# A change to a kernel

A Trainium2 kernel in Tile for eight cores. Each change is traced through the code before it is run; then its result is given, and at the end why.

## The inputs

From the reference program:

~~~python
D_MODEL = 1024
BATCH = 1
SEQ = 256
DEPTH = 2
GRID_W = 64
CTX_LEN = 256
N_EVEN = (DEPTH + 1) // 2
N_ODD = DEPTH // 2
N_MOD = 9
D_FF = 2816
EPS = 1e-6
CONV_DIM = D_MODEL // 2
CONV_WIDTH = 31
CONV_PAD = (CONV_WIDTH - 1) // 2
HEAD_DIM = 64
ATT_HEADS = 8
ATT_KV_HEADS = 2
ATT_GROUP = ATT_HEADS // ATT_KV_HEADS
ATT_DIM = ATT_HEADS * HEAD_DIM
KV_DIM = ATT_KV_HEADS * HEAD_DIM
WINDOW = 128
BLOCK = 128
ROPE_BASE = 10000.0
ROPE_FREQS = HEAD_DIM // 4
Q_OFF = 2 * CONV_DIM
K_OFF = Q_OFF + ATT_DIM
V_OFF = K_OFF + KV_DIM
EVEN_IN = V_OFF + KV_DIM
EVEN_MIX = CONV_DIM + ATT_DIM
ML_HEADS = 4
ML_HEAD_DIM = D_MODEL // ML_HEADS
ML_DIM = ML_HEADS * ML_HEAD_DIM
ML_CHUNK = 128
ODD_IN = 4 * ML_DIM + 4 * ML_HEADS
FORGET_BIAS = 3.0
kernel_name = "hybrid_conv_swa_mlstm_dit_prefix"
_drawn_inputs = setup_float32
def setup_float32(seed: int = 0) -> dict:
    key = jax.random.key(0)
    ks = iter(jax.random.split(key, 32))
    f32 = jnp.float32
    D = D_MODEL
    def nrm(shape, s):
        return jax.random.normal(next(ks), shape, f32) * s
    def gain(shape):
        return 1.0 + nrm(shape, 0.02)
    gate_offset = jnp.tile(jnp.repeat(jnp.array([0.0, FORGET_BIAS], f32), ML_HEADS), 2)
    return {
        "x": nrm((BATCH, SEQ, D), 1.0),
        "c": nrm((BATCH, D), 1.0),
        "ctx": nrm((BATCH, CTX_LEN, D), 1.0),
        "c_ctx": nrm((D,), 1.0),
        "mod_w": nrm((DEPTH, D, N_MOD * D), 0.5 * D ** -0.5),
        "mod_b": nrm((DEPTH, N_MOD * D), 0.02),
        "ffn1_norm": gain((DEPTH, D)),
        "ffn1_w_gu": nrm((DEPTH, D, 2 * D_FF), D ** -0.5),
        "ffn1_w_d": nrm((DEPTH, D_FF, D), D_FF ** -0.5),
        "mix_norm": gain((DEPTH, D)),
        "ffn2_norm": gain((DEPTH, D)),
        "ffn2_w_gu": nrm((DEPTH, D, 2 * D_FF), D ** -0.5),
        "ffn2_w_d": nrm((DEPTH, D_FF, D), D_FF ** -0.5),
        "ev_w_in": nrm((N_EVEN, D, EVEN_IN), D ** -0.5),
        "ev_conv_w": nrm((N_EVEN, CONV_WIDTH, CONV_DIM), CONV_WIDTH ** -0.5),
        "ev_conv_b": nrm((N_EVEN, CONV_DIM), 0.02),
        "ev_conv_ln_g": gain((N_EVEN, CONV_DIM)),
        "ev_conv_ln_b": nrm((N_EVEN, CONV_DIM), 0.02),
        "ev_sink": nrm((N_EVEN, ATT_HEADS), 0.5),
        "ev_w_out": nrm((N_EVEN, EVEN_MIX, D), EVEN_MIX ** -0.5),
        "od_w_in": nrm((N_ODD, D, ODD_IN), D ** -0.5),
        "od_b_gate": gate_offset[None] + nrm((N_ODD, 4 * ML_HEADS), 0.3),
        "od_norm_g": gain((N_ODD, ML_DIM)),
        "od_w_out": nrm((N_ODD, ML_DIM, D), ML_DIM ** -0.5),
        "final_norm": gain((D,)),
    }
def setup_float32(seed=0):
    import zlib
    import numpy as np
    out = dict(_drawn_inputs(seed))
    spreads = {}
    factors = {'ffn1_norm': 8.0,
     'mix_norm': 6.194,
     'ffn2_norm': 8.0,
     'ev_conv_b': 29.833,
     'ev_conv_ln_g': 52.407,
     'ev_conv_ln_b': 48.128,
     'ev_sink': 8.0,
     'od_norm_g': 64.0,
     'final_norm': 8.192}
    for name, (base, spread) in spreads.items():
        noise = np.random.default_rng([zlib.crc32(name.encode()), seed]).standard_normal(out[name].shape)
        drawn = base * np.exp(spread * noise) if base else spread * noise
        out[name] = __import__('jax').numpy.asarray(drawn.astype(out[name].dtype))
    for name, factor in factors.items():
        out[name] = (out[name] * factor).astype(out[name].dtype)
    return out
def setup_inputs():
    return {k: jnp.asarray(v).astype(jnp.bfloat16) for k, v in setup_float32(0).items()}
~~~

## The kernel

This version passes the check below. Parts that the changes do not touch are left out, as marked.

~~~python
import numpy as np
import ml_dtypes
from concourse import mybir
import concourse.bass as bass
BF, HF, F32, U16 = mybir.dt.bfloat16, mybir.dt.float16, mybir.dt.float32, mybir.dt.uint16
AF = mybir.ActivationFunctionType
ALU = mybir.AluOpType
AX = mybir.AxisListType
PSUM = bass.MemoryType.PSUM
NEG = -1e30
EPS = 1e-6
R8 = ("core_a", "core_b", "hbm")
R4 = ("core_a", "core_b")
MJ = (128, 128, 96)
# ... lines 15 to 23 left out
def _tables():
# ... lines 25 to 31 left out
    C = np.zeros((128, 256), np.float32)
# ... lines 33 to 38 left out
        C[p], S[p] = np.cos(ang) * sc, sgn * np.sin(ang) * sc
# ... lines 40 to 53 left out
def kernel(tc, ins, outs):
    import contextlib
    nc = tc.nc
    PE, V, A, G, SP = nc.tensor, nc.vector, nc.scalar, nc.gpsimd, nc.sync
# ... lines 58 to 63 left out
    groups = [list(range(8))]
    ST = ("C", "L")
    VI = {"L": 0, "C": 1}
    with contextlib.ExitStack() as es:
        W = es.enter_context(tc.sbuf_pool(name="w", bufs=1))
# ... lines 69 to 75 left out
        def ps(tag, shape, dt=F32):
            uid[0] += 1
            return P.tile(shape, dt, name=f"{LB[0]}_{uid[0]}", tag=tag)
        def tmp(tag, shape, dt=F32, bufs=None):
            uid[0] += 1
            kw = {} if bufs is None else {"bufs": bufs}
            return T.tile(shape, dt, name=f"{LB[0]}t{uid[0]}", tag=tag, **kw)
        def sh(tag, shape, dt=F32):
            return tmp(tag, shape, dt, bufs=1)
        def keep(name, shape, dt=F32):
            return K.tile(shape, dt, name=name)
# ... lines 87 to 90 left out
        identb = keep("identb", [128, 128], BF)
# ... lines 92 to 97 left out
        A.dma_start(out=craw[0:8, :], in_=ins["c"].rearrange("o (k p) -> (o k) p", p=128))
        A.dma_start(out=craw[8:16, :], in_=ins["c_ctx"].rearrange("(k p) -> k p", p=128))
        A.dma_start(out=identb[:], in_=eye_d[:])
        A.dma_start(out=xraw["C"][:], in_=ins["ctx"][0].rearrange("(b p) d -> p b d", p=128))
        A.dma_start(out=rowsA[18:20, :], in_=ins["ffn1_norm"][:, :])
        A.dma_start(out=xraw["L"][:], in_=ins["x"][0].rearrange("(b p) d -> p b d", p=128))
# ... lines 104 to 144 left out
        def load_ffn(l, f, depth=None):
            load_gate(l, f, depth)
            load_gu(l, f, 1, depth)
            load_down(l, f, depth)
# ... lines 149 to 155 left out
        wrow = keep("wrow", [32, 128], BF)
        sinkb = keep("sinkb", [128, 1], BF)
        wgt = W.tile([128, 8, 128], BF, name="wgt")
        wgs = W.tile([128, 8, 16], BF, name="wgs")
        wdo = W.tile([128, 2, 1024], BF, name="wdo")
        mlm = keep("mlm", [128, 2, 2, 128], BF)
        od = {}
        def load_rows():
# ... lines 164 to 171 left out
            ld(sinkb[:], ins["ev_sink"][0:1, 0:1].to_broadcast([128, 1]))
# ... lines 173 to 184 left out
        def load_od():
            odw = od["w"] = W.tile([128, 8, 4, 256], BF, name="odw", tag="big")
# ... lines 187 to 192 left out
        def load_wdo():
            for j in range(2):
                ld(wdo[:, j, :], ins["od_w_out"][0, j * 128:j * 128 + 128, :], D1)
        load_mod(1)
        ld(rowsA[0:18, :], ins["mod_b"].rearrange("l (c r n) -> (l c) r n", c=9, r=8)[:, bass.ds(spid, 1), :].rearrange("a r n -> a (r n)"))
        load_mod(0)
        load_gate(0, 1)
        identh = keep("identh", [128, 128], HF)
        V.tensor_copy(identh[:], identb[:])
        ident = identh[:]
        perm, ropeC, ropeS = tabh[:, 0:128], tabh[:, 128:384], tabh[:, 384:640]
        mB, mA = tabb[:, 0:256], tabb[:, 128:384]
        ones = keep("ones", [128, 128], BF)
        V.memset(ones[:], 1.0)
        wz = keep("wz", [128, 512], BF)
        V.memset(wz[:], 0.0)
        onesf = keep("onesf", [128, 512], F32)
        V.memset(onesf[:], 1.0)
        mhalf = keep("mhalf", [128, 2], F32)
        V.memset(mhalf[:], -0.5)
        zt = {(s, i): X.tile([128, 8, 264], U16, name=f"z{s}{i}") for s in ST for i in range(2)}
        yt = {(s, i): X.tile([128, 8, 256], HF, name=f"y{s}{i}") for s in ST for i in range(2)}
# ... lines 215 to 221 stand in the diff
        def pp(l, st):
            return (l * 3 + st) % 2
        def zb(s, l, st):
            return zt[s, pp(l, st)][:].bitcast(HF)
        def zss(s, l, st):
            return zt[s, pp(l, st)][:, :, 258:262].bitcast(F32)
        def yb(s, l, st):
            return yt[s, pp(l, st)]
        def send(dst, src, **kw):
            sem = cc.sems[semi[0]]
            semi[0] += 1
            inc = cc.remote_dma_broadcast_einops(dst, src, remote_sem=sem, **kw)
            cc.wait_inc(sem, inc, acquire=[dst])
        vp = V.partition_id()
        sc = keep("sc", [128, 8, 2], HF)
        pc = ps("m", [128, 16], BF)
        PE.transpose(pc[:], craw[:], identb[0:16, 0:16])
        A.activation(sc[:], pc[:].rearrange("p (v k) -> p k v", v=2), AF.Silu)
        colA, colB = keep("colA", [128, 32], F32), keep("colB", [128, 32], F32)
        x = {}
        def load_x(s):
            p = ps("u", [128, 256], BF)
            for b in range(2):
                PE.transpose(p[:, b * 128:b * 128 + 128], xraw[s][:, b, :], identb[:])
            x[s] = tmp(f"x{s}", [128, 256])
            V.tensor_copy(x[s][:], p[:])
        def first_cols():
            p = ps("m", [128, 32], BF)
            PE.transpose(p[:], rowsA[:], identb[0:32, 0:32])
            V.tensor_copy(colA[:], p[:])
        mods = {l: keep(f"mods{l}", [128, 9, 2], F32) for l in range(2)}
        amod = {}
        GC = {(0, 0): 18, (1, 0): 19}
        def gain_col(l, st):
# ... lines 256 to 258 left out
            return colB[:, o:o + 1]
        def mod_gain(l, st):
            a = keep(f"am{l}{st}", [128, 2], F32)
            V.tensor_scalar(a[:], mods[l][:, 3 * st + 1, :], 1.0, gain_col(l, st), op0=ALU.add, op1=ALU.mult)
            amod[l, st] = a
        def mod_first(cs):
            for c in cs:
                p = ps("m", [128, 2])
# ... lines 267 to 275 left out
        def mod_slab(l, lo=0, hi=None):
# ... lines 277 to 288 left out
            send(mbuf[l][:], mp[:].rearrange("p n v -> p (n v)"), repeat="R p f -> S p R f")
        def mod_take(l):
# ... lines 291 to 293 left out
            m = mods[l][:, c0:9, :]
            V.tensor_copy(m, view[:, :, bass.ds(vp, 1), :].rearrange("p c d v -> p c (d v)"))
            V.tensor_tensor(m, m, colA[:, l * 9 + c0:l * 9 + 9].unsqueeze(2).to_broadcast([128, n, 2]), op=ALU.add)
            for st in range(3):
# ... lines 298 to 300 left out
                if st != 1:
                    V.tensor_scalar(mods[l][:, 3 * st + 2, :], mods[l][:, 3 * st + 2, :], 0.5, None, op0=ALU.mult)
        ident2 = keep("ident2", [128, 64], BF)
        dum = keep("dum", [128, 1], F32)
        sinkc = keep("sinkc", [128, 1], F32)
        lnh = keep("lnh", [128, 2], F32)
        wconv = W.tile([128, 16, 64], BF, name="wconv")
        def late_cols():
            p = ps("m", [128, 32], BF)
            PE.transpose(p[:], rowsB[:], identb[0:32, 0:32])
            V.tensor_copy(colB[:], p[:])
            V.tensor_copy(sinkc[:], sinkb[:])
            V.tensor_scalar(lnh[:], colB[:, 8:10], 0.5, None, op0=ALU.mult)
        def conv_weights():
            p = ps("m", [128, 32], BF)
            PE.transpose(p[:, 0:31], wrow[0:31, :], identb[0:31, 0:31])
            wh = keep("wh", [128, 16], BF)
            V.memset(wh[:], 0.0)
            V.tensor_scalar(wh[0:64, :], p[0:64, 0:31:2], 0.5, None, op0=ALU.mult)
            V.tensor_scalar(wh[64:128, 0:15], p[64:128, 1:31:2], 0.5, None, op0=ALU.mult)
            wh_[0] = wh
        wh_ = [None]
        def conv_diag(part):
            i = slice(part * 8, part * 8 + 8)
            V.tensor_tensor(wconv[:, i], ident2[:].unsqueeze(1).to_broadcast([128, 8, 64]),
                            wh_[0][:, i].unsqueeze(2).to_broadcast([128, 8, 64]), op=ALU.mult)
        zpt, sqt = {}, {}
        last = [None]
        def pub_a(s, l, st):
# ... lines 330 to 338 stand in the diff
            for b in range(2):
                PE.matmul(pr[:, b:b + 1], lhsT=sq[:, b * 128:b * 128 + 128], rhs=ones[:, 0:1], start=True, stop=True)
            last[0] = V.tensor_scalar(zp[:, 258:262].bitcast(F32), pr[:], 1.0 / 1024, EPS / 8, op0=ALU.mult, op1=ALU.add)
            send(zt[s, pp(l, st)][:, :, 0:SW], zp[:, 0:SW], repeat="R p f -> S p R f")
        rt = {}
        def row_bc(cols, dst_ps, m):
            for b in range(2):
                PE.matmul(dst_ps[:, b * 128:b * 128 + 128], lhsT=cols[:, b:b + 1].to_broadcast([128, m]), rhs=ident, start=True, stop=True)
        def rstd_a(s, l, st):
            ms, rs = tmp("ms", [128, 2]), tmp("rs", [128, 2], HF)
            V.reduce_sum(ms[:], zss(s, l, st).rearrange("p r b -> p b r"), axis=AX.X)
            G.tensor_tensor(rs[:], ms[:], mhalf[:], op=ALU.pow)
            rt[s] = rs
        def rstd_b(s, dt=F32):
            p = ps("m", [128, 256])
            row_bc(rt[s], p, 128)
            r = tmp("rstd" if dt == F32 else "rstd16", [128, 256], dt)
            A.copy(r[:], p[:])
            rt[s] = r
        def reduce_y(s, l, st):
            y = yb(s, l, st)
            p = ps("m", [128, 256])
            if (l, st) == (1, 1):
                for b in range(2):
                    for h in range(4):
                        PE.matmul(p[:, b * 128:b * 128 + 128], lhsT=ident, rhs=y[:, 2 * h + b, 0:128], start=h == 0, stop=h == 3)
            else:
                for r in range(8):
                    PE.matmul(p[:], lhsT=ident, rhs=y[:, r, :], start=r == 0, stop=r == 7)
            xn = tmp(f"x{s}", [128, 256])
            v = VI[s]
            last[0] = V.scalar_tensor_tensor(xn[:], p[:], mods[l][:, 3 * st + 2, v:v + 1], x[s][:], op0=ALU.mult, op1=ALU.add)
            x[s] = xn
        def evac_y(yp, eng, py, dp=None):
            dp = eng if dp is None else dp
            if eng % 2 == 0:
                A.copy(yp[:, 2 * dp:2 * dp + 2, :], py[:])
            else:
                V.tensor_copy(yp[:, 2 * dp:2 * dp + 2, :], py[:])
        def ffn(s, l, st, halves=False, mids=()):
# ... lines 379 to 382 left out
            def gate_tile(j):
                m = MJ[j]
                pg = ps("g", [128, 257])
# ... lines 386 to 394 left out
                tg = tmp("tg", [128, 256])
# ... lines 396 to 412 left out
            if halves:
                pys = [ps(t, [128, 4, 128]) for t in ("y", "y", "g", "u")]
                yph = [tmp("yp", [128, 8, 128], HF) for _ in range(2)]
                for h in range(2):
                    tk = slice(h * 128, h * 128 + 128)
                    for js in ((0, 1), (2,)):
                        for q in range(2):
                            for e in range(4):
                                dd = q * 4 + e
                                for j in js:
                                    m = MJ[j]
                                    PE.matmul(pys[2 * h + q][:, e, :], lhsT=d[0:m, j, dd * 128:dd * 128 + 128], rhs=hs[j][0:m, tk], start=e == 0 and j == 0, stop=j == 2 and e == 3)
                    A.copy(yph[h][:, 0:4, :], pys[2 * h][:])
                    V.tensor_copy(yph[h][:, 4:8, :], pys[2 * h + 1][:])
                    send(yb(s, l, st)[:, :, tk], yph[h][:], rearrange="R p S f -> S p R f")
                return
            yp = tmp("yp", [128, 8, 256], HF)
            def mm(py, dp, e, j, **kw):
                m, dd = MJ[j], dp * 2 + e
                PE.matmul(py[:, e, :], lhsT=d[0:m, j, dd * 128:dd * 128 + 128], rhs=hs[j][0:m, :], **kw)
            pys = [ps(t, [128, 2, 256]) for t in ("y", "y", "g")]
            for dp in range(3):
                for e in range(2):
                    for j in range(2):
                        mm(pys[dp], dp, e, j, start=e == 0 and j == 0, stop=False)
            yield
            for dp in range(3):
                for e in range(2):
                    mm(pys[dp], dp, e, 2, start=False, stop=e == 1)
                evac_y(yp, dp, pys[dp])
            yield
            py = ps("u", [128, 2, 256])
            for e in range(2):
                for j in range(3):
                    mm(py, 3, e, j, start=j == 0, stop=j == 2)
            evac_y(yp, 3, py)
            yield
            send(yb(s, l, st)[:], yp[:], rearrange="R p S f -> S p R f")
        ev = {s: {} for s in ST}
        def ev_prep():
            for h in range(2):
                V.tensor_copy(ident2[h * 64:h * 64 + 64, :], identb[h * 64:h * 64 + 64, h * 64:h * 64 + 64])
            for s in ST:
                up = ev[s]["up"] = keep(f"up{s}", [128, 288], HF)
                V.memset(up[:], 0.0)
        def exp_set():
            A.activation(dum[:], mhalf[:, 0:1], AF.Exp)
        def silu_set():
            A.activation(dum[:], mhalf[:, 0:1], AF.Silu)
        def ev_mm(s, name):
            z, e = zb(s, 0, 1), ev[s]
            w, m, tag = {"vg": (wvg, 128, "g"), "qk": (wqk, 128, "u"), "v": (wv, 64, "g")}[name]
            p = e[name] = ps(tag, [m, 257])
            for k in range(8):
                PE.matmul(p[:], lhsT=w[:, k, :], rhs=z[:, k, 0:257], start=k == 0, stop=k == 7)
        def ev_vg(s):
            e = ev[s]
            e["a"] = keep(f"a{s}", [128, 256], HF)
            pa = e["vg"]
            ba, bh = tmp("ba", [128, 1]), tmp("bh", [128, 1])
            V.tensor_copy(ba[:], pa[:, 256:257])
            V.tensor_scalar(bh[:], pa[:, 256:257], 0.5, None, op0=ALU.mult)
            tv = sh("s11", [128, 256])
            last[0] = V.tensor_tensor(tv[:], pa[:, 0:256], rt[s][:], op=ALU.mult)
            th, tb = sh("th", [64, 256]), sh("tb", [64, 256])
            A.activation(th[:], tv[64:128, :], AF.Tanh, scale=0.5, bias=bh[64:128, :])
            A.activation(tb[:], tv[0:64, :], AF.Identity, bias=ba[0:64, :])
            e["th"], e["tb"] = th, tb
        def ev_u(s, h=None):
            e = ev[s]
            if h != 1:
                V.scalar_tensor_tensor(e["up"][0:64, 15:271], e["th"][:], 1.0, e["tb"][:], op0=ALU.add, op1=ALU.mult)
            if h != 0:
                V.scalar_tensor_tensor(e["up"][64:128, 14:270], e["th"][:], 1.0, e["tb"][:], op0=ALU.add, op1=ALU.mult)
        def ev_qk(s):
# ... lines 488 to 491 left out
            bq, tq = tmp("bq", [128, 1]), sh("s12", [128, 256])
            V.tensor_copy(bq[:], pb[:, 256:257])
            V.tensor_tensor(tq[:], pb[:, 0:256], rt[s][:], op=ALU.mult)
            if s == "C":
                V.tensor_scalar(q[:], tq[0:64, :], bq[0:64, :], 0.125, op0=ALU.add, op1=ALU.mult)
                A.activation(k_[:], tq[64:128, :], AF.Identity, bias=bq[64:128, :])
            else:
                qk = e["qks"] = sh("qk", [128, 256], HF)
                A.activation(qk[:], tq[:], AF.Identity, bias=bq[:])
        def ev_rope():
            e = ev["L"]
            qk = e["qks"]
            pr = ps("u", [128, 256])
            PE.matmul(pr[:], lhsT=perm, rhs=qk[:], start=True, stop=True)
            t1, t2 = sh("s8", [128, 256], HF), sh("s9", [128, 256], F32)
            V.tensor_tensor(t1[:], qk[:], ropeC, op=ALU.mult)
            V.tensor_tensor(t2[:], pr[:], ropeS, op=ALU.mult)
            V.tensor_tensor(e["q"][:], t1[0:64, :], t2[0:64, :], op=ALU.add)
            V.tensor_tensor(e["k"][:], t1[64:128, :], t2[64:128, :], op=ALU.add)
        def ev_v(s):
            e = ev[s]
            pv = e["v"]
            bv, tv, vt = tmp("bv", [64, 1]), sh("s10", [64, 256]), sh("vt", [64, 256], HF)
# ... lines 515 to 547 left out
        def ev_ln_a(s):
# ... lines 549 to 555 left out
            rs = tmp("rs", [128, 2], HF)
            G.tensor_tensor(rs[:], mq[:], mhalf[:], op=ALU.pow)
            e["ln"] = (nm, rs)
        def ev_ln_b(s):
            e = ev[s]
            nm, rs = e["ln"]
            pl = ps("y", [64, 2, 256])
            row_bc(nm, pl[:, 0, :], 64)
            row_bc(rs, pl[:, 1, :], 64)
            dd = sh("s10", [64, 256])
# ... lines 566 to 604 left out
        def ev_trans(s, b):
            e = ev[s]
            nb = 4 if s == "L" else 2
            pt = ps("u" if s == "L" else "g", [128, nb, 128], HF)
            for kb in range(nb):
                PE.transpose(pt[:, kb, :], e["pn"][b][:, kb * 128:kb * 128 + 128], ident)
            if b and s == "C":
                A.copy(e["PT"][:, :, b * 128:b * 128 + 128], pt[:])
            else:
                V.tensor_copy(e["PT"][:, :, b * 128:b * 128 + 128], pt[:])
        def ev_av(s):
            e = ev[s]
            nb = 4 if s == "L" else 2
            po = ps("y", [64, 256])
            for kb in range(nb):
                vv = e["v"][:, kb, :] if kb < 2 else ev["C"]["v"][:, kb - 2, :]
                PE.matmul(po[:], lhsT=vv, rhs=e["PT"][:, kb, :], start=kb == 0, stop=kb == nb - 1)
            (A.copy if s == "C" else V.tensor_copy)(e["a"][64:128, :], po[:])
        def ev_out(s):
            a = ev[s]["a"]
            yp = tmp("yp", [128, 8, 256], HF)
            for dp in range(4):
                py = ps("yygu"[dp], [128, 2, 256])
                for e in range(2):
                    dd = dp * 2 + e
                    PE.matmul(py[:, e, :], lhsT=weo[:, dd * 128:dd * 128 + 128], rhs=a[:], start=True, stop=True)
                evac_y(yp, 1 if dp == 1 else 0, py, dp)
                yield
            send(yb(s, 0, 1)[:], yp[:], rearrange="R p S f -> S p R f")
        kT = keep("kT", [128, 2, 512], HF)
        vT = keep("vT", [128, 4, 260], HF)
        Gr = keep("Gr", [65, 512], F32)
        gr = keep("gr", [65, 512], F32)
        Mr = keep("Mr", [65, 256], F32)
        gn = sh("s14", [65, 512])
        mC = keep("mC", [65, 2], F32)
        own = keep("own", [65, 128], F32)
        ownh, oneh = keep("ownh", [128, 128], HF), keep("oneh", [128, 128], HF)
        qT = keep("qT", [128, 2, 128], HF)
        zq = keep("zq", [128, 8, 132], HF)
        rq = keep("rq", [128, 128], F32)
        oth = keep("oth", [128, 2, 128], F32)
        gc = keep("gc", [128, 2, 4], F32)
        flr = keep("flr", [128, 2], F32)
        Dt = {d: keep(f"Dt{d}", [128, 4, 128], HF) for d in range(2)}
        def od_prep():
            G.memset(wgt[:], 0.0)
            G.memset(vT[:, :, 256:257], 1.0)
            G.memset(ownh[:], 0.0)
            G.memset(oneh[:], 1.0)
            od["spr"], od["irw"] = sh("s2", [65, 512]), sh("s4", [65, 512])
            for t in (od["spr"], od["irw"]):
                G.memset(t[:], 0.0)
        def od_prep2():
# ... lines 659 to 674 stand in the diff
                    else:
# ... lines 676 to 682 stand in the diff
            rng = slice(o, o + 256)
            pg = od[s, "gates"]
            bg, nb = tmp("ba", [128, 1]), tmp("bh", [128, 1])
            tg = sh("s11", [128, 256])
            V.tensor_tensor(bg[:], pg[:, 256:257], colB[:, 10:11], op=ALU.add)
            V.tensor_tensor(tg[:], pg[:, 0:256], rt[s][:], op=ALU.mult)
# ... lines 689 to 696 stand in the diff
            o = 0 if s == "C" else 256
            pk = od[s, f"k{c}"]
            bk, tk = tmp("bq", [128, 1]), tmp("tg", [128, 256])
            V.tensor_copy(bk[:], pk[:, 256:257])
            V.tensor_tensor(tk[:], pk[:, 0:256], rt[s][:], op=ALU.mult)
            A.activation(kT[:, c, o:o + 256], tk[:], AF.Identity, bias=bk[:])
        def od_v(s, c):
            pv = od[s, f"v{c}"]
# ... lines 705 to 711 stand in the diff
            for c in range(2):
# ... lines 713 to 719 stand in the diff
            V.tensor_copy(zq[:, :, 0:128], z[:, :, bass.ds(vb * 128, 128)])
            V.tensor_copy(zq[:, :, 128:129], z[:, :, 256:257])
        def od_rq():
# ... lines 723 to 740 stand in the diff
            end = Gr[:, 255:256]
            V.tensor_tensor_scan(Gr[:, r], onesf[0:65, r], spr[:, r], 0.0, op0=ALU.mult, op1=ALU.add)
            V.scalar_tensor_tensor(gr[:, r], Gr[:, r], end, irw[:, r], op0=ALU.subtract, op1=ALU.add)
            V.reduce_max(mC[:, 0:1], gr[:, r], axis=AX.X)
            V.tensor_scalar(mC[:, 1:2], end, -1.0, mC[:, 0:1], op0=ALU.mult, op1=ALU.max)
            G.tensor_copy(gn[0:1, r], gr[0:1, r])
            G.tensor_copy(gn[64:65, r], gr[64:65, r][:, ::-1])
        def od_scan_l():
            spr, irw = od["spr"], od["irw"]
            r = slice(256, 512)
            V.tensor_tensor_scan(Gr[:, r], onesf[0:65, r], spr[:, r], 0.0, op0=ALU.mult, op1=ALU.add)
# ... lines 752 to 761 stand in the diff
                else:
                    m, g_ = Mr[64:65, bass.ds(128 - vb * 128, 128)][:, ::-1], Gr[64:65, bass.ds(384 - vb * 128, 128)][:, ::-1]
                V.tensor_scalar(ownh[p:p + 1, :], m, -1.0, None, op0=ALU.mult)
                V.scalar_tensor_tensor(ownh[p + 32:p + 33, :], m, -1.0, ownh[p:p + 1, :], op0=ALU.mult, op1=ALU.subtract)
                V.tensor_tensor(own[p:p + 1, :], g_, m, op=ALU.subtract)
        pmt = {}
        def decay_mask():
            for d in range(2):
                pm = pmt[d] = ps("g", [128, 3, 128])
                PE.matmul(pm[:, 1:3, :], lhsT=identb[:], rhs=mlm[:, d, :, :], start=True, stop=False)
        def decay_g():
            pp_ = od["pg"] = []
            for d in range(2):
                r = 64 * d
                p = ps("m", [128, 4])
# ... lines 777 to 779 left out
        def decay_c():
            for d in range(2):
                V.tensor_copy(gc[:, d, :], od["pg"][d][:])
        def decay_b(d):
# ... lines 784 to 786 left out
            PE.matmul(pm[:, 1:3, :], lhsT=oneh[r:r + 33, :], rhs=ownh[r:r + 33, :].unsqueeze(1).to_broadcast([33, 2, 128]), start=False, stop=True)
            pf = ps("m", [128, 1])
            PE.matmul(pf[:], lhsT=own[r:r + 1, :], rhs=onesf[r:r + 1, 0:1], start=True, stop=True)
            for b in range(4):
                A.activation(Dt[d][:, b, :], pm[:, 0 if b < 2 else b - 1, :], AF.Exp, bias=gc[:, d, b:b + 1])
            A.activation(flr[:, d:d + 1], pf[:], AF.Exp)
        def od_scores():
            pS = od["pS"] = ps("u", [128, 4, 128])
            for b in range(4):
                for c in range(2):
                    PE.matmul(pS[:, b, :], lhsT=kT[:, c, b * 128:b * 128 + 128], rhs=qT[:, c, :], start=c == 0, stop=c == 1)
        def od_pw(d):
# ... lines 799 to 849 stand in the diff
            p = ps(tag, [128, 512])
            for i in range(n):
                PE.matmul(p[:], lhsT=ones[:], rhs=wz[:], start=True, stop=True)
        def drive(name, gen, inserts=None):
            inserts = dict(inserts or {})
            i = 0
            LB[0] = name
            for _ in gen:
                i += 1
                for j in sorted(inserts):
                    if j <= i:
                        for n, f in inserts.pop(j):
                            LB[0] = n
                            f()
                LB[0] = name
            for j in sorted(inserts):
                for n, f in inserts[j]:
                    LB[0] = n
                    f()
# ... lines 869 to 875 left out
        def I(n, f, *a):
            return (n, lambda: f(*a))
        def turn(s, l, st):
            pl, pst = (l, st - 1) if st else (l - 1, 2)
            n = f"x{s}{l}{st}"
            return [[I(n, reduce_y, s, pl, pst)], [I(n, pub_a, s, l, st)], [I(n, pub_b, s, l, st)], [I(n, rstd_a, s, l, st)]]
        LB[0] = "start"
        load_x("C")
        first_cols()
        mod_first((1, 0))
        pub_a("C", 0, 0)
        after(last[0])
        pub_b("C", 0, 0)
        warm(5)
# ... lines 890 to 893 left out
        pub_b("L", 0, 0)
        rstd_a("C", 0, 0)
# ... lines 896 to 901 left out
        def jobs(e):
            for n, f in e:
                LB[0] = n
                f()
        def gload(fn, *a):
            def f():
                after(last[0])
                fn(*a)
                gate[0] = None
            return ("ld", f)
        drive("ffC00", ffn("C", 0, 0), {3: [I("cw", ev_prep)], 6: [I("start", rstd_a, "L", 0, 0)], 9: [I("mod", mod_first, (2,))]})
        t = turn("C", 0, 1)
        cd = [I("cw", conv_diag, i) for i in range(2)]
        drive("ffL00", ffn("L", 0, 0), {1: [I("mod", mod_slab, 0)], 2: t[0] + [I("mod", late_cols), I("mod", mod_take, 0)] + t[1], 3: t[2] + [gload(load_gate, 0, 2, D2), I("cw", conv_weights)], 4: [cd[0]], 5: t[3] + [cd[1]], 6: [I("cw", exp_set), I("evC", ev_mm, "C", "vg"), I("evC", rstd_b, "C"), I("evC", ev_vg, "C")], 7: [I("evC", ev_u, "C")]})
        t = turn("L", 0, 1)
        tc_ = turn("C", 0, 2)
# ... lines 918 to 921 left out
        def ev_o(s, n):
            for _ in range(n):
                next(evo[s], None)
        jobs([I("evC", ev_cv, "C"), I("evC", ev_cv, "C"), I("evC", ev_mm, "C", "qk"), I("evC", ev_stat, "C"), gload(lambda: (load_gu(0, 2, 1, D2), load_down(0, 2, D2))), I("evC", ev_qk, "C")])
        jobs(t[0] + t[1] + [I("atC", ev_scores, "C", 0), I("atC", ev_scores, "C", 1)] + t[2] + [I("evC", ev_mm, "C", "v"), I("warm", warm, 5, "y"), I("lnC", ev_ln_a, "C"), I("evC", ev_v, "C"), I("atC", ev_soft, "C"), I("evC", ev_vt, "C")])
        jobs([I("atC", ev_trans, "C", 0), I("atC", ev_trans, "C", 1), I("lnC", ev_ln_b, "C"), I("atC", ev_av, "C"), I("evL", ev_mm, "L", "vg")] + t[3] + [I("lnC", ev_ln_c, "C"), I("evL", rstd_b, "L")])
        jobs([I("outC", ev_o, "C", 5), I("evL", ev_vg, "L"), I("evL", ev_mm, "L", "qk"), I("evL", ev_u, "L"), I("evL", ev_qk, "L"), I("evL", ev_mm, "L", "v"), I("evL", ev_cv, "L")])
        jobs(tc_[0] + tc_[1] + [I("evL", ev_cv, "L")] + tc_[2] + [I("evL", ev_rope), I("evL", ev_v, "L"), I("evL", ev_stat, "L"), gload(load_slab, 1, D1), I("atL", ev_scores, "L", 0), I("atL", ev_scores, "L", 1), I("evL", ev_vt, "L"), I("warm", warm, 4, "y")] + tc_[3] + [I("cw", silu_set), I("lnL", ev_ln_a, "L"), I("atL", ev_soft, "L")])
        t = turn("L", 0, 2)
        mids = ([I("lnL", ev_ln_b, "L"), I("atL", ev_trans, "L", 0), I("atL", ev_trans, "L", 1), I("lnL", ev_ln_c, "L")],)
        drive("ffC02", ffn("C", 0, 2, mids=mids), {2: [I("atL", ev_av, "L")], 3: [I("outL", ev_o, "L", 5)], 5: [I("mod", mod_slab, 1, 0, 3)], 6: t[0] + t[1] + [I("mod", mod_slab, 1, 3, 6)], 7: t[2] + [I("mod", mod_slab, 1, 6)], 8: t[3]})
        t = turn("C", 1, 0)
        drive("ffL02", ffn("L", 0, 2), {3: [I("mod", mod_take, 1)] + t[0] + [gload(load_ffn, 1, 1, D2)], 4: t[1], 5: t[2], 8: t[3]})
# ... lines 935 to 949 stand in the diff
        jobs(t[0] + t[1] + [I("warm", warm, 4)] + t[2] + [I("warm", warm, 9)] + t[3])
        drive("ffL12", ffn("L", 1, 2, True))
        LB[0] = "final"
        gate_f = mods[1][:, 8, 0:1]
        fin, fsq = keep("fin", [128, 256], HF), keep("fsq", [128, 256], BF)
        xf = keep("xf", [128, 256])
        fs, fr = keep("fs", [128, 2], F32), keep("fr", [128, 2], F32)
        fo_ = W.tile([128, 2, 8, 128], BF, name="fo", tag="big")
        fo = [fo_[:, b] for b in range(2)]
        y = yb("L", 1, 2)
        warm(6)
        def fin_a(b):
            tk = slice(b * 128, b * 128 + 128)
            p = ps("m", [128, 128])
            for r in range(8):
                PE.matmul(p[:], lhsT=ident, rhs=y[:, r, tk], start=r == 0, stop=r == 7)
            V.scalar_tensor_tensor(xf[:, tk], p[:], gate_f, x["L"][:, tk], op0=ALU.mult, op1=ALU.add)
            A.activation(fsq[:, tk], xf[:, tk], AF.Square)
            V.tensor_scalar(fin[:, tk], xf[:, tk], colB[:, 4:5], None, op0=ALU.mult)
            pt, pq = ps("u", [128, 128], HF), ps("m", [128, 1])
            PE.transpose(pt[:], fin[:, tk], ident)
            PE.matmul(pq[:], lhsT=fsq[:, tk], rhs=ones[:, 0:1], start=True, stop=True)
            fp = tmp("fp", [128, 132], U16)
            A.copy(fp[:, 0:128].bitcast(HF), pt[:])
            V.tensor_scalar(fp[:, 128:130].bitcast(F32), pq[:], 1.0 / 1024, EPS / 8, op0=ALU.mult, op1=ALU.add)
            send(zt["L", b][:, :, 0:130], fp[:, 0:130], repeat="R p f -> S p R f")
        def fin_b(b):
            fb = zt["L", b]
            V.reduce_sum(fs[:, b:b + 1], fb[:, :, 128:130].bitcast(F32).rearrange("p r b -> p b r"), axis=AX.X)
            G.tensor_tensor(fr[:, b:b + 1], fs[:, b:b + 1], mhalf[:, 0:1], op=ALU.pow)
            for r0, r1, e in ((0, 5, V), (5, 8, A)):
                o, i = fo[b][:, r0:r1, :], fb[:, r0:r1, 0:128].bitcast(HF)
                if e is A:
                    A.mul(o, i, fr[:, b:b + 1])
# ... lines 984 to 990 left out
~~~

## The check

Each version is built for the chip and then run in the instruction-level simulator with its race detector on. The run must end, and the outputs must be finite and agree with the reference within bounds. A version can fail by a data race, a semaphore race, a deadlock, NaN or inf, wrong values, a read of memory that it has not written, or a refusal by the build. The simulator fills memory that was never written with NaN and refuses most reads of bytes that still belong to an earlier tile. Tile gives a tile its slot at its first write; tiles of one tag take their slots in the order in which the code first writes them, while other ready work may be reordered; a deadlock over slots is found when the kernel is built. The race detector takes semaphore waits and drains, with what follows from them, as order. Queue order serves between TensorE's matmuls and transposes, except in the row-tile case below; on another engine it does not order a compute instruction's write after an earlier compute instruction's read, whatever the distance. It also counts as data races, when nothing orders them, two engines on one PSUM bank and 32-partition quadrant, reads included; two matmuls from different row tiles of one tiling mode into one bank and quadrant; and two Pool instructions in which different Q7 cores both read or both write the same 16 partitions, the cores being counted from each operand's start partition. A wait on an engine's compute instruction covers its earlier compute instructions. Most reads of SBUF or PSUM bytes last written under another tensor's name are refused, padding included.

## Change 1, to the kernel above

~~~diff
--- before.py
+++ after.py
@@ -215,7 +215,7 @@
         lnbuf = {s: X.tile([128, 8, 4], F32, name=f"ln{s}") for s in ST}
         mbuf = {l: X.tile([128, 8, 2 * (9 - MOFF[l])], F32, name=f"mb{l}") for l in range(2)}
         allb = [t[:] for t in (*zt.values(), *yt.values(), *lnbuf.values(), *mbuf.values())]
-        cc = es.enter_context(tc.collective(replica_groups=groups, shared_outs=allb, sems=29))
+        cc = es.enter_context(tc.collective(replica_groups=groups, shared_outs=allb, sems=30))
         es.enter_context(tc.manual_schedule(engines={ET.PE, ET.DVE, ET.Activation, ET.Pool}))
         semi = [0]
         SW = 262
@@ -330,9 +330,27 @@
             v = VI[s]
             zp = zpt[s] = tmp(f"zp{s}", [128, 264], U16, bufs=1)
             sq = sqt[s] = tmp("sq", [128, 256], BF)
-            A.activation(sq[:], x[s][:], AF.Square)
-            last[0] = V.tensor_scalar(zp[:, 0:256].bitcast(HF), x[s][:], amod[l, st][:, v:v + 1], None, op0=ALU.mult)
+            pub_tk(s, l, st, slice(0, 256))
             V.tensor_copy(zp[:, 256:258].bitcast(HF), mods[l][:, 3 * st, v:v + 1].to_broadcast([128, 2]))
+        def pub_tk(s, l, st, tk):
+            v = VI[s]
+            A.activation(sqt[s][:, tk], x[s][:, tk], AF.Square)
+            last[0] = V.tensor_scalar(zpt[s][:, tk].bitcast(HF), x[s][:, tk], amod[l, st][:, v:v + 1], None, op0=ALU.mult)
+        def turn_half(s, l, st, b, pl, pst):
+            v, tk = VI[s], slice(b * 128, b * 128 + 128)
+            if b == 0:
+                zpt[s] = tmp(f"zp{s}", [128, 264], U16, bufs=1)
+                sqt[s] = tmp("sq", [128, 256], BF)
+                xo[s] = x[s]
+                x[s] = tmp(f"x{s}", [128, 256])
+                V.tensor_copy(zpt[s][:, 256:258].bitcast(HF), mods[l][:, 3 * st, v:v + 1].to_broadcast([128, 2]))
+            y = yb(s, pl, pst)
+            p = ps("m", [128, 128])
+            for r in range(8):
+                PE.matmul(p[:], lhsT=ident, rhs=y[:, r, tk], start=r == 0, stop=r == 7)
+            last[0] = V.scalar_tensor_tensor(x[s][:, tk], p[:], mods[pl][:, 3 * pst + 2, v:v + 1], xo[s][:, tk], op0=ALU.mult, op1=ALU.add)
+            pub_tk(s, l, st, tk)
+        xo = {}
         def pub_b(s, l, st):
             zp, sq = zpt[s], sqt[s]
             pr = ps("m", [128, 2])
@@ -659,16 +677,18 @@
             hv = vp // 2
             od["vb"] = vp % 2
             V.tensor_copy(wgt[:].rearrange("p k (g x) -> p k g x", x=32)[:, :, :, 0:1], wgs[:].rearrange("p k (g h) -> p k g h", h=4)[:, :, :, bass.ds(hv, 1)])
-        OT = {"gates": "m", "k0": "g", "k1": "u", "v0": "u", "v1": "u", "q": "y", "o": "y"}
+        OT = {"gates": "m", "k0": "g", "k1": "u", "v0": "u", "v1": "g", "q": "y", "o": "y"}
         def od_mm(s, name):
             z, odw = zb(s, 1, 1), od["w"]
-            if name in "qo":
-                p = ps(OT[name], [128, 2, 129])
-                for c in range(2):
+            if name[0] in "qo":
+                if name[1:] != "1":
+                    p = od[s, name[0]] = ps(OT[name[0]], [128, 2, 129])
+                p = od[s, name[0]]
+                for c in ([int(name[1])] if name[1:] else range(2)):
                     for k in range(8):
                         PE.matmul(p[:, c, :], lhsT=odw[:, k, 0 if name == "q" else 3, c * 128:c * 128 + 128], rhs=zq[:, k, 0:129], start=k == 0, stop=k == 7)
             else:
-                p = ps(OT[name], [128, 257])
+                p = od[s, name] = ps("y" if (s, name) == ("L", "v1") else OT[name], [128, 257])
                 for k in range(8):
                     if name == "gates":
                         w = wgt[:, k, :]
@@ -676,7 +696,6 @@
                         c = int(name[1]) * 128
                         w = odw[:, k, 1 if name[0] == "k" else 2, c:c + 128]
                     PE.matmul(p[:], lhsT=w, rhs=z[:, k, 0:257], start=k == 0, stop=k == 7)
-            od[s, name] = p
         def od_gates(s):
             spr, irw = od["spr"], od["irw"]
             o = 0 if s == "C" else 256
@@ -689,8 +708,8 @@
             V.tensor_scalar(nb[:], bg[:], -1.0, None, op0=ALU.mult)
             A.activation(spr[0:1, rng], tg[32:33, :], AF.Softplus, scale=-1.0, bias=nb[32:33, :])
             A.activation(spr[64:65, rng], tg[96:97, :][:, ::-1], AF.Softplus, scale=-1.0, bias=nb[96:97, :])
-            V.tensor_scalar(irw[0:1, rng], tg[0:1, :], bg[0:1, :], None, op0=ALU.add)
-            V.tensor_scalar(irw[64:65, rng], tg[64:65, :][:, ::-1], bg[64:65, :], None, op0=ALU.add)
+            A.activation(irw[0:1, rng], tg[0:1, :], AF.Identity, bias=bg[0:1, :])
+            A.activation(irw[64:65, rng], tg[64:65, :][:, ::-1], AF.Identity, bias=bg[64:65, :])
             if s == "L":
                 A.activation(dum[:], mhalf[:, 0:1], AF.Exp)
         def od_k(s, c):
@@ -705,7 +724,10 @@
             bk, tk, vt = tmp("bq", [128, 1]), tmp("tu", [128, 256]), tmp("sg", [128, 256], HF, bufs=3)
             V.tensor_copy(bk[:], pv[:, 256:257])
             V.tensor_tensor(tk[:], pv[:, 0:256], rt[s][:], op=ALU.mult)
-            A.activation(vt[:], tk[:], AF.Identity, bias=bk[:])
+            if s == "C":
+                A.activation(vt[:], tk[:], AF.Identity, bias=bk[:])
+            else:
+                V.tensor_scalar(vt[:], tk[:], bk[:], None, op0=ALU.add)
             od["vt", c] = vt
         def od_vt(s):
             o = 0 if s == "C" else 2
@@ -713,7 +735,7 @@
                 pt = ps("u", [128, 2, 128], HF)
                 for b in range(2):
                     PE.transpose(pt[:, b, :], od["vt", c][:, b * 128:b * 128 + 128], ident)
-                (A.copy if c else V.tensor_copy)(vT[:, o:o + 2, c * 128:c * 128 + 128], pt[:])
+                (A.copy if c or s == "L" else V.tensor_copy)(vT[:, o:o + 2, c * 128:c * 128 + 128], pt[:])
         def od_own():
             vb = od["vb"]
             z = zb("L", 1, 1)
@@ -723,18 +745,20 @@
             V.tensor_copy(rq[:], rt["L"][:, bass.ds(od["vb"] * 128, 128)])
         def od_q():
             pq = od["L", "q"]
+            bq, tq = tmp("bq2", [128, 2, 1]), tmp("tg", [128, 2, 128])
+            V.tensor_scalar(bq[:], pq[:, :, 128:129], 1.0 / 16, None, op0=ALU.mult)
+            V.tensor_tensor(tq[:], pq[:, :, 0:128], rq[:].unsqueeze(1).to_broadcast([128, 2, 128]), op=ALU.mult)
             for c in range(2):
-                bq, tq = tmp("bq", [128, 1]), tmp("tg", [128, 128])
-                V.tensor_copy(bq[:], pq[:, c, 128:129])
-                V.tensor_tensor(tq[:], pq[:, c, 0:128], rq[:], op=ALU.mult)
-                V.tensor_scalar(qT[:, c, :], tq[:], bq[:], 1.0 / 16, op0=ALU.add, op1=ALU.mult)
-        def od_o():
+                A.activation(qT[:, c, :], tq[:, c, :], AF.Identity, scale=1.0 / 16, bias=bq[:, c, :])
+        def od_o(c):
             po = od["L", "o"]
-            for c in range(2):
-                bo, to = tmp("bo", [128, 1]), tmp("to", [128, 128])
-                V.tensor_scalar(bo[:], po[:, c, 128:129], 0.5, None, op0=ALU.mult)
-                V.tensor_tensor(to[:], po[:, c, 0:128], rq[:], op=ALU.mult)
-                od["to", c], od["bo", c] = to, bo
+            bo, to = tmp("bo", [128, 1]), tmp("to", [128, 128])
+            V.tensor_scalar(bo[:], po[:, c, 128:129], 0.5, None, op0=ALU.mult)
+            V.tensor_tensor(to[:], po[:, c, 0:128], rq[:], op=ALU.mult)
+            A.activation(oth[:, c, :], to[:], AF.Tanh, scale=0.5, bias=bo[:])
+        def od_oth():
+            V.tensor_scalar(oth[:], oth[:], 1.0, 0.5, op0=ALU.add, op1=ALU.mult)
+            V.tensor_tensor(oth[:], oth[:], colB[:, 5:7].unsqueeze(2).to_broadcast([128, 2, 128]), op=ALU.mult)
         def od_scan_c():
             spr, irw = od["spr"], od["irw"]
             r = slice(0, 256)
@@ -752,10 +776,11 @@
             V.tensor_tensor(gr[:, r], irw[:, r], Gr[:, r], op=ALU.add)
             G.tensor_copy(gn[0:1, r], gr[0:1, r])
             G.tensor_copy(gn[64:65, r], gr[64:65, r][:, ::-1])
-        def od_scan_m():
+        def od_scan_m(d):
             vb, r = od["vb"], slice(256, 512)
-            V.tensor_tensor_scan(Mr[:], gr[:, r], gr[:, r], mC[:, 1:2], op0=ALU.max, op1=ALU.max)
-            for d in range(2):
+            if d == 0:
+                V.tensor_tensor_scan(Mr[:], gr[:, r], gr[:, r], mC[:, 1:2], op0=ALU.max, op1=ALU.max)
+            if True:
                 p = 64 * d
                 if d == 0:
                     m, g_ = Mr[0:1, bass.ds(vb * 128, 128)], Gr[0:1, bass.ds(vb * 128 + 256, 128)]
@@ -799,51 +824,49 @@
             pw = od["pw", d] = sh(("s5", "s6")[d], [128, 4, 128], HF)
             V.tensor_tensor(pw[:], od["pS"][:], Dt[d][:], op=ALU.mult)
         def od_attn():
-            for c in range(2):
-                A.activation(oth[:, c, :], od["to", c][:], AF.Tanh, scale=0.5, bias=od["bo", c][:])
-            V.tensor_scalar(oth[:], oth[:], 1.0, 0.5, op0=ALU.add, op1=ALU.mult)
-            num, rn = [], []
+            num, dn, rn = [], tmp("dn", [128, 2]), tmp("rn", [128, 2])
+            h0, hs_ = sh("s10", [128, 256]), sh("s11", [128, 256], HF)
             for d in range(2):
                 pw = od["pw", d]
                 pn = ps("m", [128, 257])
                 for b in range(4):
                     PE.matmul(pn[:], lhsT=pw[:, b, :], rhs=vT[:, b, 0:257], start=b == 0, stop=b == 3)
                 num.append(pn)
-            warm(10)
-            h0, hs_ = sh("s10", [128, 256]), sh("s11", [128, 256], HF)
+            od_mm("L", "o1")
             for d in range(2):
-                dn, r_ = tmp("dn", [128, 1]), tmp("rn", [128, 1])
-                A.activation(dn[:], num[d][:, 256:257], AF.Abs)
-                V.tensor_tensor(dn[:], dn[:], flr[:, d:d + 1], op=ALU.max)
-                V.reciprocal(r_[:], dn[:])
+                A.activation(dn[:, d:d + 1], num[d][:, 256:257], AF.Abs)
+                V.tensor_tensor(dn[:, d:d + 1], dn[:, d:d + 1], flr[:, d:d + 1], op=ALU.max)
+                V.reciprocal(rn[:, d:d + 1], dn[:, d:d + 1])
                 if d == 0:
-                    V.tensor_scalar(h0[:], num[0][:, 0:256], r_[:], None, op0=ALU.mult)
+                    A.mul(h0[:], num[0][:, 0:256], rn[:, 0:1])
                 else:
-                    V.scalar_tensor_tensor(hs_[:], num[1][:, 0:256], r_[:], h0[:], op0=ALU.mult, op1=ALU.add)
+                    V.scalar_tensor_tensor(hs_[:], num[1][:, 0:256], rn[:, 1:2], h0[:], op0=ALU.mult, op1=ALU.add)
+            od_o(1)
             hsq, ss = sh("s12", [128, 256]), tmp("oss", [128, 1])
             A.activation(hsq[:], hs_[:], AF.Square, scale=1.0 / 16, accum_out=ss[:])
-            silu_set()
-            rs, dg = tmp("ors", [128, 1]), sh("dg", [128, 128], HF)
+            rs, R = tmp("ors", [128, 1], HF), sh("R", [128, 128])
             V.tensor_scalar(ss[:], ss[:], EPS, None, op0=ALU.add)
             G.tensor_tensor(rs[:], ss[:], mhalf[:, 0:1], op=ALU.pow)
-            V.tensor_scalar(dg[:], ident, rs[:], None, op0=ALU.mult)
+            od_oth()
             ot = keep("ot", [128, 2, 128], HF)
+            pt = ps("u", [128, 2, 128], HF)
             for c in range(2):
-                pt = ps("u", [128, 128])
-                PE.matmul(pt[:], lhsT=hs_[:, c * 128:c * 128 + 128], rhs=dg[:], start=True, stop=True)
-                V.scalar_tensor_tensor(ot[:, c, :], pt[:], colB[:, 5 + c:6 + c], oth[:, c, :], op0=ALU.mult, op1=ALU.mult)
+                PE.transpose(pt[:, c, :], hs_[:, c * 128:c * 128 + 128], ident)
+            V.tensor_tensor(ot[:], pt[:], oth[:], op=ALU.mult)
             yp = tmp("yp", [128, 8, 128], HF)
+            pys = [ps("y", [128, 4, 128]) for _ in range(2)]
             for dq in range(2):
-                py = ps("y", [128, 4, 128])
                 for e in range(4):
                     dd = dq * 4 + e
                     for c in range(2):
-                        PE.matmul(py[:, e, :], lhsT=wdo[:, c, dd * 128:dd * 128 + 128], rhs=ot[:, c, :], start=c == 0, stop=c == 1)
-                if dq:
-                    A.copy(yp[:, 4:6, :], py[:, 0:2, :])
-                    V.tensor_copy(yp[:, 6:8, :], py[:, 2:4, :])
-                else:
-                    A.copy(yp[:, 0:4, :], py[:])
+                        PE.matmul(pys[dq][:, e, :], lhsT=wdo[:, c, dd * 128:dd * 128 + 128], rhs=ot[:, c, :], start=c == 0, stop=c == 1)
+                if dq == 0:
+                    pR = ps("u", [128, 128])
+                    PE.matmul(pR[:], lhsT=rs[:].to_broadcast([128, 128]), rhs=ident, start=True, stop=True)
+                    A.copy(R[:], pR[:])
+            silu_set()
+            for dq in range(2):
+                V.tensor_tensor(yp[:, 4 * dq:4 * dq + 4, :], pys[dq][:], R[:].unsqueeze(1).to_broadcast([128, 4, 128]), op=ALU.mult)
             send(yb("L", 1, 1)[:, :, 0:128], yp[:], rearrange="R p S f -> S p R f")
             warm(8)
         def warm(n, tag="g"):
@@ -935,15 +958,15 @@
         t = turn("L", 1, 0)
         drive("ffC10", ffn("C", 1, 0), {2: [gload(load_od)], 6: [I("prep", od_prep)], 4: t[0] + t[1], 5: t[2], 8: t[3]})
         t = turn("C", 1, 1)
-        drive("ffL10", ffn("L", 1, 0), {4: t[0] + t[1], 5: t[2], 6: [I("prep", od_prep2)], 8: t[3]})
-        t = turn("L", 1, 1)
-        jobs([I("odC", od_mm, "C", "gates"), I("odC", rstd_b, "C"), I("odC", od_mm, "C", "k0"), I("odC", od_mm, "C", "k1"), I("odC", od_gates, "C"), I("odC", od_k, "C", 0)])
-        jobs(t[0] + t[1] + [I("odC", od_k, "C", 1), I("odC", od_mm, "C", "v0")] + t[2])
-        jobs([gload(lambda: (load_wdo(), load_ffn(1, 2, 3))), I("odC", od_mm, "C", "v1"), I("warm", warm, 3), I("scan", od_scan_c), I("odC", od_v, "C", 0), I("odC", od_v, "C", 1), I("odC", od_vt, "C")])
-        jobs([I("odL", od_mm, "L", "gates")] + t[3] + [I("odL", od_own), I("odL", rstd_b, "L"), I("odL", od_gates, "L"), I("odL", od_rq)])
+        drive("ffL10", ffn("L", 1, 0, True), {4: t[0] + t[1], 5: t[2], 6: [I("prep", od_prep2)], 8: t[3]})
+        jobs([I("odC", od_mm, "C", "gates"), I("odC", rstd_b, "C"), I("odC", od_mm, "C", "k0"), I("odC", od_k, "C", 0)])
+        jobs([I("xL", turn_half, "L", 1, 1, b, 1, 0) for b in range(2)])
+        jobs([I("odC", od_mm, "C", "k1"), I("odC", od_gates, "C"), I("xL", pub_b, "L", 1, 1), I("odC", od_mm, "C", "v0"), I("odC", od_k, "C", 1), I("odC", od_v, "C", 0)])
+        jobs([gload(lambda: (load_wdo(), load_ffn(1, 2, 3))), I("odC", od_mm, "C", "v1"), I("odC", od_v, "C", 1), I("scan", od_scan_c)])
+        jobs([I("odL", od_mm, "L", "gates"), I("xL", rstd_a, "L", 1, 1), I("odC", od_vt, "C"), I("odL", od_own), I("odL", rstd_b, "L"), I("odL", od_gates, "L"), I("odL", od_rq)])
         jobs([I("odL", od_mm, "L", "k0"), I("odL", od_mm, "L", "k1"), I("odL", od_k, "L", 0), I("scan", od_scan_l), I("odL", od_mm, "L", "q")])
-        jobs([I("scan", od_scan_m), I("odL", od_k, "L", 1), I("decay", decay_mask), I("decay", decay_g), I("odL", od_mm, "L", "v0"), I("decay", decay_c), I("decay", decay_b, 0), I("decay", decay_b, 1), I("odL", od_mm, "L", "v1")])
-        jobs([I("odL", od_q), I("odL", od_v, "L", 0), I("odL", od_scores), I("odL", od_v, "L", 1), I("odL", od_mm, "L", "o"), I("odL", od_pw, 0), I("odL", od_pw, 1), I("odL", od_vt, "L"), I("odL", od_o)])
+        jobs([I("odL", od_k, "L", 1), I("scan", od_scan_m, 0), I("odL", od_mm, "L", "v0"), I("decay", decay_mask), I("decay", decay_g), I("decay", decay_c), I("decay", decay_b, 0), I("odL", od_q), I("scan", od_scan_m, 1), I("odL", od_mm, "L", "v1"), I("decay", decay_b, 1)])
+        jobs([I("odL", od_v, "L", 0), I("odL", od_v, "L", 1), I("odL", od_scores), I("odL", od_mm, "L", "o0"), I("odL", od_vt, "L"), I("odL", od_pw, 0), I("odL", od_pw, 1), I("odL", od_o, 0)])
         LB[0] = "odat"
         od_attn()
         t = turn("L", 1, 2)
~~~

### Trace

1. Hunks in order.
 - `sems` goes from 29 to 30.
 - `pub_a` is split into `pub_tk`. New `turn_half` touches tags "zp", "sq", "x", "m".
 - `OT["v1"]` becomes "g", and "y" for L. `od_mm` accepts "o0" and "o1" in one "y" tile and stores `od[s, name]` early.
 - `od_gates` moves the `irw` rows to ScalarE. `od_v` and `od_vt` swap engines for L.
 - `od_q` uses tag "bq2" and writes `qT` on ScalarE. `od_o(c)` writes `oth`, and `od_oth` folds in the gain.
 - `od_scan_m(d)` is split by direction.
 - `od_attn`: `ot` is formed before normalisation, and `R` scales `yp` afterwards.
 - Schedule: ffL10 uses halves, and the odd-layer jobs are reordered.

2. Semaphores. `send` takes `cc.sems[semi[0]]` once per call. ffL10 sent once and now sends twice (h=0, h=1). The two `turn_half` calls share one `pub_b`. The count is 28 + 1 = 29, within the 30, so no semaphore is reused.

3. Can a half be read before it lands? The sends target `yb(s, l, st)[:, :, tk]`, 0:128 then 128:256, each with `acquire=[dst]`. `turn_half` b=0 reads `y[:, r, 0:128]` and b=1 the rest. `pp(1,0)` is 3 % 2 = 1, so this is `yt["L",1]`. Its next writer, ffL12, needs every core's z(1,2), which follows both halves' reads there. Closed.

4. `turn_half` tiles. b=0 writes `zp[:, 256:258]`, and `pub_tk` writes 0:128 then 128:256. `pub_b` writes 258:262 and sends 0:262, so every column is written under the same tile. `xo[s]` keeps the old x. `sq` is filled in both halves before `pub_b` reads it. The operands are one PSUM tensor plus SBUF, legal for VectorE.

5. Slots of "m". Two tiles live at once (`num`) show at least two slots. The order is gates C, `rstd_b` C, half 0, half 1, and only then `od_gates` C. Does half 0 wait on the gates tile? Slots come from a free pool at first write. The `rstd_b` tile is freed by `A.copy(r[:], p[:])`, so half 0 takes that slot, and half 1 takes it after the VectorE read. No cycle.

6. Slots of "y". q is read by `od_q` before L v1 is written. o0 takes q's freed slot. `pys` needs v1's slot (read by `od_v` L 1) and o's (read by `od_o(1)`, printed before `pys`). VectorE reaches `od_o(1)` without needing `pys`. Closed.

7. Slots of "g" and "u". The two `decay_mask` tiles follow the reads of C v1 and L k0. `od_vt` L runs while `pS` holds a "u" slot, and `od_pw` does not depend on `od_vt`, so at worst PE waits for `od_pw`. `pt` and `pR` follow those reads. Closed.

8. o0 and o1 share a bank. `od_o(0)` reads `po[:, 0, ...]` before o1's matmuls in program order, and the same-bank accesses of one tile are serialised. o1's start clears bits, not data, as the Trainium skill says on PSUM. Column group 0 is complete by then. Closed.

9. `od_scan_m(0)` writes `ownh` rows 0 and 32 and `own` row 0. `decay_b(0)` reads `oneh[0:33]`, `ownh[0:33]` and `own[0:1]`. d=1 uses rows 64 and 96, written before `decay_b(1)`. The unwritten middle rows come from `G.memset(ownh[:], 0.0)`. The body of `decay_g` is left out in part.

10. Algebra. `od_q`: t/16 + b/16 equals the old (t+b)/16. `irw` via Identity with bias is the old add. `od_vt` C still precedes the L values, and "sg" has three slots for two live. `R`: lhsT = rs broadcast and rhs = identity give R[m,n] = rs[n], the token's factor, and it commutes with the projection. In exact arithmetic the result is unchanged.

11. Range, however. Old: `dg = ident * rs`, so `pt` held normalised h (at most 16 in magnitude, since the mean square over 256 is 1), and `ot` stayed near 16·64 = 1024. New: `V.tensor_tensor(ot[:], pt[:], oth[:], op=ALU.mult)` stores raw h × gate × gain in `ot`, an HF tile. The gain is `od_norm_g` times 64. Can |h|·64 exceed 65504, that is |h| > about 1020?

12. Size of h. `mix_norm` is about 6.2, so z has rms near 6.5. q, k, v and the gate preactivations have about that spread. q·k/16 has spread near 42 and is signed. h = num / max(|den|, flr), where den is a signed sum that can cancel while num does not, since the v vectors differ. flr is the exponential of minus a running maximum, typically well below 1, so it rarely limits this.

13. Rough frequency. Take a leading token and a second of relative weight ε, averaging about 0.2. The amplification exceeds A with probability about 0.64·ε/A. The largest of some 128 open-gated components of v2 − v1 is near 24, so overflow needs A near 40, giving about 0.0035. There are 256 latent tokens × 4 heads × 2 directions = 2048 cases, so several overflows are expected. For the old code to overflow `hs_` itself, A must be 64 times larger: about 0.1 expected cases, consistent with its passing.

14. Consequence. Such an `ot` entry becomes fp16 infinity, unless the conversion saturates, on which the Trainium skill does not say. The `wdo` matmul mixes it over all outputs of that token, with infinities of either sign giving NaN. `R` cannot undo it, and `yp` carries it to the residual.

15. Weighing. Semaphores, slots, banks and written bytes close. `ot` in half precision before normalisation is the one open place. It depends on data rather than schedule, and the estimate makes it more likely than not. The forecast is non-finite values from `ot`, with passing as the alternative if the denominators cancel less than estimated.

Verdict before the run: it produces NaN or inf (chance of passing: 42 in 100).

### Result

The version produced NaN or inf.

~~~text
concourse.bass_interp.WorkerFailure: Worker process crashed during simulation: 3 (exit code 1), 4 (exit code 1), 6 (exit code 1)
Worker 3 raised bass_rust.NonfiniteError: ot_2257 has 8 nonfinite elements, 0.048828125%
(The other workers' errors are in this exception's `raised`, and on stderr.)
~~~

## Trying a fix

Step 11 found it: `ot_2257` is the half-precision `ot`, whose product with the 64-fold gain passes 65504. Worker 3's 8 nonfinite elements at 0.048828125% make 16384, one `ot[:, c, :]` read by the `wdo` matmuls. Moving 64 from `oth` into `rs` restores the range, product unchanged.

~~~diff
--- before.py
+++ after.py
@@ -758,5 +758,5 @@
             A.activation(oth[:, c, :], to[:], AF.Tanh, scale=0.5, bias=bo[:])
         def od_oth():
-            V.tensor_scalar(oth[:], oth[:], 1.0, 0.5, op0=ALU.add, op1=ALU.mult)
+            V.tensor_scalar(oth[:], oth[:], 1.0, 0.5 / 64, op0=ALU.add, op1=ALU.mult)
             V.tensor_tensor(oth[:], oth[:], colB[:, 5:7].unsqueeze(2).to_broadcast([128, 2, 128]), op=ALU.mult)
         def od_scan_c():
@@ -846,5 +846,5 @@
             A.activation(hsq[:], hs_[:], AF.Square, scale=1.0 / 16, accum_out=ss[:])
             rs, R = tmp("ors", [128, 1], HF), sh("R", [128, 128])
-            V.tensor_scalar(ss[:], ss[:], EPS, None, op0=ALU.add)
+            V.tensor_scalar(ss[:], ss[:], 1.0 / 4096, EPS / 4096, op0=ALU.mult, op1=ALU.add)
             G.tensor_tensor(rs[:], ss[:], mhalf[:, 0:1], op=ALU.pow)
             od_oth()
~~~

`ot` becomes h times gate times a gain near 1, about as large as `hs_`, which already fits half precision. The power -0.5 of `(ss + EPS) / 4096` is 64 times the old `rs`, at most 64000, so it fits too. No tile, instruction or order is added. Small entries lose little. The remaining risk is an `hs_` entry near 65504, or a later race or bound that the stop at `ot` hid. Chance of passing: 85 in 100.

The patched version was refused by the build.

~~~text
(TensorScalarPtr: I-2145)Source Kernel "test_kernel:timed_kernel"File "kernel.py",line 789 [INTERNAL_ERROR] [NCC_IBIR243] Access pattern out of bounds. Pattern: [[256,1],[-1,128]] - Please open a support ticket at https:/issues/new. You may also be able to obtain more information using the 'XLA_IR_DEBUG' and 'XLA_HLO_DEBUG' environment variables.
~~~

### A second try, on top of the first

The run names no nonfinite `ot` and stops at another fault. The first patch leaves the refused code alone and the unpatched version reached the simulator, so this fault was likely hidden. Counting from the diff's hunk header, line 789 is the first `V.tensor_scalar` into `ownh` in `od_scan_m`. `[[256,1],[-1,128]]` is `m` for d=1: one 256-wide row of `Mr`, read backwards from a register-held start. The real start is 255 or 127, so all reads fit; the bound check likely sees only a fixed part. Change 1 split `od_scan_m` and moved d=1. The repair needs register-held reads that run forwards. Reversing `Mr` and `Gr` row 64 at fixed addresses supplies them; `g_` has the same form. Row 64 of `spr` is free after `od_scan_l`.

~~~diff
--- before.py
+++ after.py
@@ -786,5 +786,8 @@
                     m, g_ = Mr[0:1, bass.ds(vb * 128, 128)], Gr[0:1, bass.ds(vb * 128 + 256, 128)]
                 else:
-                    m, g_ = Mr[64:65, bass.ds(128 - vb * 128, 128)][:, ::-1], Gr[64:65, bass.ds(384 - vb * 128, 128)][:, ::-1]
+                    spr = od["spr"]
+                    V.tensor_copy(spr[64:65, 0:256], Mr[64:65, :][:, ::-1])
+                    V.tensor_copy(spr[64:65, r], Gr[64:65, r][:, ::-1])
+                    m, g_ = spr[64:65, bass.ds(vb * 128, 128)], spr[64:65, bass.ds(vb * 128 + 256, 128)]
                 V.tensor_scalar(ownh[p:p + 1, :], m, -1.0, None, op0=ALU.mult)
                 V.scalar_tensor_tensor(ownh[p + 32:p + 33, :], m, -1.0, ownh[p:p + 1, :], op0=ALU.mult, op1=ALU.subtract)
~~~

Element j of the new `m` is `Mr` at 255 - (128·vb + j), the element read before; `g_` follows with 511. The register-held forms are those of d=0, and fixed backward reads already occur in `gn`. No tile is added, and the copies and their readers share VectorE under Tile's tracking. The risk is a left-out use of `spr` or of its tag in between, or a bound check that turns on something else. Chance of passing: 80 in 100.

The patched version passed the check.

The patched version passed, so both stops are gone; it was not run on a chip. The two constants cure the overflow with change 1 kept, at the price of small `ot` entries nearer half precision's lower end. The forward reads cure the refusal for two more VectorE copies. They read the same values from in-range addresses as before, so the second patch mends only the form that the build refused. The second try took the fault as likely hidden because the unpatched version reached the simulator. That does not follow, since the check as described builds a version before it simulates it. Why the same backward reads were accepted before change 1, and in change 1 before the first patch, stays open. That `spr` is free rests partly on left-out lines. No printed line needs the same mend.

## Why change 1 failed

Half precision ends at 65504, which is number-format arithmetic on the code's dtypes. Before the change, `dg` made the matmul into `pt` normalise, so the gate and the gain of `od_norm_g` met a value of at most 16 and no `ot` entry came near that end.

The second fault stood in the build. A build may refuse an access pattern although every address it takes at run time lies inside the tensor, as the backward reads of `Mr` with a register-held start do. The rule comes from the message and from the reads recounted in the second try. Nothing printed shows how the check arrives at its bound. The kernel before the change held the same expressions and passed, and the unpatched change 1 reached the simulator with them. The split and move of d=1 are therefore not shown to be the trigger.

On a chip (not run) the product fits HF no better: whether it becomes infinity or is clipped, the value is lost, so this is more than a checker's objection.

The trace in hindsight. Step 11 decided it: it set raw h × gate × gain against 65504 and found the bound of about 1020 on |h|. Step 11 says that the old `ot` stayed near 1024, where 1024 is about its ceiling. Step 13 slips once: "about 0.0035" from 0.64·ε/A with ε = 0.2 and A = 40 is 0.0032, or about 6.6 of 2048 cases; the conclusion stands. Steps 12 and 13 rest on a guess about how the denominators cancel. The result fits that guess but does not measure it, as no denominator is printed. It also settles the doubt in step 14 for the simulator, where the values come out nonfinite.

Step 9 follows the rows that the two directions of `od_scan_m` write, and rests on lines left out of `decay_g`. It does not look at how the moved d=1 reads address `Mr` and `Gr`, where the build later objected. Step 15 is therefore wrong to call `ot` the one open place. The patched version ran to its end with the semaphores, slots and banks of steps 2 to 8 as the change left them, so its pass bears those closures out.

To carry over. When a change moves a normalisation past a product, bound the unnormalised value times every gain folded in against the range of the half-precision tile that now holds it, particularly where a signed denominator can cancel. For a backward read with a register-held start, in-range addresses alone do not show that the build accepts it.
